# A change to a kernel

A Trainium2 kernel in raw Bass. Each change is traced through the code before it is run; then its result is given, and at the end why.

## The inputs

From the reference program:

~~~python
D_MODEL = 1024
BATCH = 1
SEQ = 2048
DEPTH = 1
D_MIX = D_MODEL
D_HYENA = D_MIX // 2
D_POOL = D_MIX - D_HYENA
HYENA_ORDER = 2
SHORT_CONV = 3
FILTER_EMB = 33
FILTER_HIDDEN = 64
FILTER_INNER = 2
DECAY_TARGET = 1e-2
FAST_DECAY_PCT = 0.3
SLOW_DECAY_PCT = 1.5
POOL_WINDOWS = (2, 4, 8, 16)
N_POOL_GROUPS = len(POOL_WINDOWS)
POOL_GROUP = D_POOL // N_POOL_GROUPS
D_HY_STREAMS = (HYENA_ORDER + 1) * D_HYENA
D_IN_PROJ = D_HY_STREAMS + D_HYENA + 2 * D_POOL
DEEPNORM_ALPHA = (2.0 * DEPTH) ** 0.25
DEEPNORM_BETA = (8.0 * DEPTH) ** -0.25
LN_EPS = 1e-5
kernel_name = "hybrid_hyena_pool_adaln_deepnorm_encoder"
_drawn_inputs = setup_inputs
def setup_inputs(seed: int = 0) -> dict:
    key = jax.random.key(seed)
    ks = jax.random.split(key, 21)
    f32 = jnp.float32
    def nrm(k, shape, scale):
        return jax.random.normal(k, shape, f32) * scale
    n = DEPTH
    return {
        "x": nrm(ks[0], (BATCH, SEQ, D_MODEL), 1.0),
        "c": nrm(ks[1], (BATCH, D_MODEL), 1.0),
        "w_ada": nrm(ks[2], (n, D_MODEL, 3 * D_MODEL), 0.5 * D_MODEL ** -0.5),
        "b_ada": nrm(ks[3], (n, 3 * D_MODEL), 0.02),
        "w_in": nrm(ks[4], (n, D_MODEL, D_IN_PROJ), D_MODEL ** -0.5),
        "b_in": nrm(ks[5], (n, D_IN_PROJ), 0.02),
        "conv_w": nrm(ks[6], (n, SHORT_CONV, D_HY_STREAMS), SHORT_CONV ** -0.5),
        "conv_b": nrm(ks[7], (n, D_HY_STREAMS), 0.02),
        "filt_w1": nrm(ks[8], (n, FILTER_EMB, FILTER_HIDDEN), FILTER_EMB ** -0.5),
        "filt_b1": nrm(ks[9], (n, FILTER_HIDDEN), 0.1),
        "filt_w_inner": nrm(ks[10], (n, FILTER_INNER, FILTER_HIDDEN, FILTER_HIDDEN), FILTER_HIDDEN ** -0.5),
        "filt_b_inner": nrm(ks[11], (n, FILTER_INNER, FILTER_HIDDEN), 0.1),
        "filt_w_out": nrm(ks[12], (n, FILTER_HIDDEN, HYENA_ORDER * 2 * D_HYENA),
                          FILTER_HIDDEN ** -0.5 * (SEQ / 8.0) ** -0.5),
        "filt_freq": 1.0 + nrm(ks[13], (n, FILTER_HIDDEN), 0.1),
        "hyena_bias": nrm(ks[14], (n, HYENA_ORDER, D_HYENA), 1.0),
        "pool_w": nrm(ks[15], (n, N_POOL_GROUPS, POOL_GROUP, POOL_GROUP), POOL_GROUP ** -0.5),
        "pool_scale": 1.0 + nrm(ks[16], (n, D_POOL), 0.1),
        "w_out": nrm(ks[17], (n, D_MIX, D_MODEL), D_MIX ** -0.5 * DEEPNORM_BETA),
        "b_out": nrm(ks[18], (n, D_MODEL), 0.02),
        "ln_g": 1.0 + nrm(ks[19], (n, D_MODEL), 0.05),
        "ln_b": nrm(ks[20], (n, D_MODEL), 0.02),
    }
def setup_inputs(seed=0):
    import zlib
    import numpy as np
    out = dict(_drawn_inputs(seed))
    spreads = {}
    factors = {'b_in': 3.832, 'pool_scale': 8.0, 'b_out': 8.0, 'ln_b': 2.95}
    for name, (base, spread) in spreads.items():
        noise = np.random.default_rng([zlib.crc32(name.encode()), seed]).standard_normal(out[name].shape)
        drawn = base * np.exp(spread * noise) if base else spread * noise
        out[name] = jnp.asarray(drawn.astype(out[name].dtype))
    for name, factor in factors.items():
        out[name] = (out[name] * factor).astype(out[name].dtype)
    return out
~~~

## The kernel

This version passes the check below. Parts that the changes do not touch are left out, as marked.

~~~python
from contextlib import ExitStack
import math
import numpy as np
import concourse.bass as bass
from concourse import mybir
F32 = mybir.dt.float32
F32R = mybir.dt.float32r
ALU = mybir.AluOpType
ACT = mybir.ActivationFunctionType
P = 128
D = 1024
L = 2048
DH = 512
NF = 2 * L
KT = D // P
PROJ = 3 * DH + DH + 2 * DH
EMB, HID = 33, 64
GS = L // P
GF = NF // P
NU = 16
CH = 512
# ... lines 22 to 25 left out
PAD = 8
# ... lines 27 to 30 left out
def _hilo(a, axis):
    hi = _round12(a)
    lo = _round12(np.asarray(a, np.float64) - hi)
    return np.ascontiguousarray(np.stack([hi, lo], axis=axis))
def shape_tables():
# ... lines 36 to 47 left out
    w1s = _hilo(parts[0], 2)
    w1f = _hilo(np.stack(parts, 2), 3)
# ... lines 50 to 53 left out
    iw1 = _hilo(back, 3)
# ... lines 55 to 57 left out
    gen = np.block([[c, -s], [s, c]])
# ... lines 59 to 61 left out
    first = np.zeros((P, P))
    first[0:64, 0:32], first[0:64, 64:96] = np.cos(a0), -np.sin(a0)
    first[0:64, 64] = 1.0 - 2.0 * (n % 2)
    first[64:128, 32:64], first[64:128, 96:128] = np.cos(a32), -np.sin(a32)
    first_inv = first.T.copy()
    first_inv[0] *= 0.5
    first_inv[64] *= 0.5
    at_row = np.array([64 * i + 32 * (t2 // 16 % 2) + 16 * (t2 // 32) + t2 % 16 for i in range(2) for t2 in range(64)])
    side_by_side = np.array([2 * r + i for i in range(2) for r in range(64)])
    def of_filter(a):
        out = np.zeros_like(a)
# ... lines 73 to 88 stand in the diff
    bands = (EMB - 1) // 2
    w = f32(2.0 * math.pi / L) * np.arange(L, dtype=f32)[:, None]
    f = np.linspace(1e-4, bands - 1, bands, dtype=f32)[None, :]
    fw = (f * w).astype(np.float64)
    z = np.concatenate([t, np.cos(fw), -np.sin(fw)], axis=-1).astype(f32)
# ... lines 94 to 97 left out
    z2 = np.concatenate([grouped(z).reshape(L, EMB).T, grouped(z[::-1]).reshape(L, EMB).T], 0)
    dec = np.stack([grouped(dec), grouped(dec[::-1])], 2)
    edge = np.ones((4, 2, PAD))
    for gi, win in enumerate(WINDOWS):
        h = win // 2
        for i in range(h):
            edge[gi, 0, i] = win / (i + h)
        for i in range(h - 1):
            edge[gi, 1, PAD - 1 - i] = win / (1 + i + h)
# ... lines 107 to 114 stand in the diff
def laid_out(given):
    return {"t_xt": np.ascontiguousarray(given["x"][0].T),
            "t_win": np.ascontiguousarray(given["w_in"][0].reshape(KT, P, PROJ // P, P).transpose(2, 1, 0, 3))}
def mm3(nc, out, w, m, start, stop):
    nc.tensor.matmul(out, w[0], m[0], start=start, stop=False, skip_group_check=True)
    nc.tensor.matmul(out, w[0], m[1], start=False, stop=False, skip_group_check=True)
    return nc.tensor.matmul(out, w[1], m[0], start=False, stop=stop, skip_group_check=True)
def f32(ap):
    return ap.bitcast(F32)
def plain(eng, sem, value):
    eng.wait_ge(sem, value)
def after(eng, sem, count):
    if not (isinstance(count, int) and count <= 0):
        eng.wait_ge(sem, count)
U = 4
# ... lines 130 to 132 left out
def pipeline(eng, units, steps, peel=(0,)):
    bodies = units // U
    steps = [step if len(step) == 3 else (*step, 2) for step in steps]
    first = max(1, *(-(-(lag + start) // U) for _, lag, start in steps))
# ... lines 137 to 153 left out
class Scope:
# ... lines 155 to 163 left out
    def sb(self, name, shape, dt=F32):
        return self.ctx.enter_context(self.nc.sbuf_tensor(f"{self.tag}_{name}", shape, dt))
    def ps(self, name, shape):
        return self.ctx.enter_context(self.nc.psum_tensor(f"{self.tag}_{name}", shape, F32))
    def sem(self, name):
        self.semaphores.append(self.nc.alloc_semaphore(f"{self.tag}_{name}"))
        return self.semaphores[-1]
    def sems(self, name, n=2):
        return [self.sem(f"{name}{i}") for i in range(n)]
    def block(self):
        return self.ctx.enter_context(self.nc.Block())
def front(nc, t, hfil, wfil, tabs, scale1, shift, rows):
# ... lines 176 to 180 left out
    with Scope(nc, "net") as s:
# ... lines 182 to 200 left out
        zeroed, loaded, step, split_hi, split_lo, copied = (
            s.sem(n) for n in ("zeroed", "loaded", "step", "split_hi", "split_lo", "copied"))
        lin_done, arg_done, turn_done, fold_done, sin_done = (
            s.sems(n) for n in ("lin_done", "arg_done", "turn_done", "fold_done", "sin_done"))
        w_in, g_in = s.sems("w_in", KT), s.sems("g_in")
        wraw_in, whi_done, wlo_done = (s.sem(n) for n in ("wraw_in", "whi_done", "wlo_done"))
        c_loaded, b_loaded, silu_done, acc_done, sum_done, cols_done, gate_done, prod_done, rows_out = (
            s.sem(n) for n in ("c_loaded", "b_loaded", "silu_done", "acc_done", "sum_done", "cols_done",
# ... lines 209 to 212 left out
        def _(sp):
            sp.dma_start(feat[0:2 * EMB, :], t["t_z"][:, :]).then_inc(loaded, 16)
            with nc.allow_non_contiguous_dma(reason="columns of small vectors"):
                for half in range(2):
                    hs = slice(64 * half, 64 * half + 64)
                    for c, src in ((0, t["filt_b1"]), (3, t["filt_freq"])):
                        sp.dma_start(cols[hs, c:c + 1], src.rearrange("o p -> p o")).then_inc(loaded, 16)
                    sp.dma_start(cols[hs, 1:3], t["filt_b_inner"][0, :, :].rearrange("i p -> p i")).then_inc(loaded, 16)
            sp.wait_ge(zeroed, 1)
            for half in range(2):
                hs = slice(64 * half, 64 * half + 64)
# ... lines 224 to 230 left out
            wsrc = t["w_ada"][0, :, :].rearrange("(k p) n -> p k n", p=P)
            for q in range(2):
                cols_q = slice(2 * D + q * CH, 2 * D + (q + 1) * CH)
                sp.dma_start(wa[:, :, cols_q], wsrc[:, :, cols_q]).then_inc(g_in[q], 16)
            with nc.allow_non_contiguous_dma(reason="columns of small vectors"):
# ... lines 236 to 248 stand in the diff
            pool.wait_ge(zeroed, 1)
            nc.gpsimd.memset(ones[:, :], 1.0).then_inc(zeroed, 1)
            pool.wait_ge(whi_done, 1)
            nc.gpsimd.tensor_tensor(wfil[:, 1, :, :], wraw[:, :, :], f32(wfil[:, 0, :, :]),
                                    ALU.subtract).then_inc(wlo_done, 1)
            pool.wait_ge(wlo_done, 1)
        @block.tensor
        def _(pe):
            def layer_product(layer):
                src, k = (feat, 2 * EMB) if layer == 0 else (h[:, :, :].rearrange("p a b -> p (a b)"), P)
                for a in range(2):
                    if layer:
                        pe.wait_ge(sin_done[a], layer)
                    for c in range(2 * a, 2 * a + 2):
                        mm = nc.tensor.matmul(ps[:, c, :], wl[0:k, layer, :], src[0:k, c * CH:(c + 1) * CH],
                                              start=True, stop=True)
                    mm.then_inc(lin_done[a], 1)
            def gate_product(q):
                pe.wait_ge(g_in[q], 16)
                for k in range(KT):
                    mm = nc.tensor.matmul(ps_gate[0:1, q, :], c_silu[:, k:k + 1],
                                          wa[:, k, 2 * D + q * CH:2 * D + (q + 1) * CH], start=k == 0, stop=k == KT - 1)
                mm.then_inc(sum_done, 1)
# ... lines 272 to 280 left out
            for j in range(16):
                mm = nc.tensor.matmul(ps_cols[:, j:j + 1], acc[:, j * P:(j + 1) * P], ones[:, :], start=True, stop=True,
                                      skip_group_check=True)
            mm.then_inc(sum_done, 1)
        @block.vector
        def _(dve):
            def weigh(k):
                dve.wait_ge(w_in[k], 16)
                if k == 0:
                    dve.wait_ge(silu_done, 1)
                    nc.vector.tensor_scalar(acc[:, :], wa[:, 0, 0:2 * D], c_silu[:, 0:1], None,
                                            ALU.mult).then_inc(acc_done, 1)
                else:
                    dve.wait_ge(acc_done, k)
                    nc.vector.scalar_tensor_tensor(out=acc[:, :], in0=wa[:, k, 0:2 * D], scalar=c_silu[:, k:k + 1],
                                                   in1=acc[:, :], op0=ALU.mult, op1=ALU.add).then_inc(acc_done, 1)
            n = 0
            for layer in range(3):
                for a in range(2):
# ... lines 300 to 302 left out
                    nc.vector.tensor_scalar(arg[:, a, :], psf[:, a, :], cols[:, layer:layer + 1], cols[:, 3:4],
                                            ALU.add, ALU.mult).then_inc(arg_done[a], 1)
                weigh(3 * layer)
                for a in range(2):
                    dve.wait_ge(turn_done[a], 2 * layer + 2)
                    for c in (C1, C2):
                        nc.vector.scalar_tensor_tensor(out=arg[:, a, :], in0=turn[:, a, :], scalar=-c,
                                                       in1=arg[:, a, :], op0=ALU.mult, op1=ALU.add).then_inc(step, 1)
# ... lines 311 to 356 left out
        for step, lag in steps:
# ... lines 358 to 363 left out
def filter_stage1(nc, t, tabs, hfil, wfil, kseq):
    with Scope(nc, "fs1") as s:
        e0 = s.sb("e0", [1, P])
        bias = s.sb("bias", [1, 2, DH])
        tab = [s.sb(f"tab{b}", [P, 2, 2, P], F32R) for b in range(3)]
        dec = [s.sb(f"dec{b}", [P, 2, DH]) for b in range(3)]
        kf = [s.sb(f"k{b}", [P, 2, DH]) for b in range(3)]
# ... lines 371 to 379 left out
        stored = s.sems("stored", 4)
        block = s.block()
        N = 2 * GS
        @block.sync
        def _(sp):
# ... lines 385 to 394 left out
            def store(n):
                sp.wait_ge(evac_done[n % 2], n // 2 + 1)
                sp.dma_start(group_rows(kseq[n % 2], n // 2), xo[n % 4][:, :, :]).then_inc(stored[n % 4], 16)
# ... lines 398 to 408 left out
        def _(pe):
            def gen(n):
# ... lines 411 to 413 left out
                for part, (a, b) in enumerate(((0, 0), (0, 1), (1, 0))):
                    for h in range(2):
                        hs = slice(64 * h, 64 * h + 64)
                        mm = nc.tensor.matmul(gen_ps[r][:, h, :], hfil[hs, a, g, :], wfil[hs, b, o, :],
                                              start=part == 0, stop=part == 2 and (g > 0 or h == 1), skip_group_check=True)
                if g == 0:
                    mm = nc.tensor.matmul(gen_ps[r][:, 0, :], e0[:, :], bias[0:1, o, :], start=False, stop=True,
                                          skip_group_check=True)
                mm.then_inc(gen_done[r], 1)
            def stage1(n):
# ... lines 424 to 427 left out
                for h in range(2):
                    for part, (a, m) in enumerate(((0, khi), (0, klo), (1, khi))):
                        for jj in range(2):
                            js = slice(64 * jj, 64 * jj + 64)
                            mm = nc.tensor.matmul(s1_ps[r][:, jj, :], tab[g % 3][js, h, a, :], m[r3][js, h, :],
                                                  start=h == 0 and part == 0, stop=h == 1 and part == 2,
                                                  skip_group_check=True)
# ... lines 435 to 463 left out
            def evac(n):
                act.wait_ge(s1_done[n % 2], n // 2 + 1)
                after(act, stored[n % 4], 16 * (n // 4))
                nc.scalar.activation(xo[n % 4][:, :, :], s1_ps[n % 2][:, :, :], ACT.Copy).then_inc(evac_done[n % 2], 1)
# ... lines 468 to 511 left out
        n, c, b, bank = q // 4, q % 4, q // 4 % 2, q % 2
# ... lines 513 to 535 left out
    def conv(self, dve, n, step, count, done, parts=1):
# ... lines 537 to 539 left out
        rows = [[self.row[:, PAD - 1 + i:PAD - 1 + i + L].rearrange("p (a j g) -> p j a g", j=parts, g=L // 32 // parts)[:, j]
                 for j in range(parts)] for i in range(3)]
# ... lines 542 to 556 left out
        self.nc, self.pj, self.first, self.base = nc, pj, first, base
# ... lines 558 to 571 left out
        j, use = part % 2, 2 * i + part // 2
# ... lines 573 to 576 left out
        src = self.pj.cv[:, 0:L].rearrange("p (q g) -> p g q", g=GS)
# ... lines 578 to 580 left out
    def read(self, act, i, part):
        j, use = part % 2, 2 * i + part // 2
        act.wait_ge(self.tr_done[j], use + 1)
        after(act, self.st_stored[j], 16 * use)
        self.nc.scalar.activation(self.st[j][:, :, :], self.px[j][:, :], ACT.Copy).then_inc(self.tr_read[j], 1)
    def store(self, sp, vx, i, part):
        j, use = part % 2, 2 * i + part // 2
        sp.wait_ge(self.tr_read[j], use + 1)
        col = P * (self.base + i)
        sp.dma_start(vx[:, 4 * part:4 * part + 4, col:col + P], self.st[j][:, :, :]).then_inc(self.st_stored[j], 16)
# ... lines 591 to 595 left out
        self.nc, self.pj, self.first, self.base = nc, pj, first, base
# ... lines 597 to 607 left out
        q, b, use = 4 * (self.first + 2 * i + 1) + c, c % 2, 2 * i + c // 2
# ... lines 609 to 620 left out
    def store(self, sp, g2, i, c):
        b, use = c % 2, 2 * i + c // 2
        sp.wait_ge(self.g2_done[b], use + 1)
        cols = slice(c * CH, (c + 1) * CH)
        sp.dma_start(g2[self.base + i, :, cols], self.pj.cv[:, cols]).then_inc(self.g2_stored, 16)
# ... lines 626 to 630 left out
def values_and_filters(nc, t, tabs, pj, scale1, shift, kseq, kfreq, vx):
    with Scope(nc, "p1") as s:
        tn = Turned(nc, s, pj, 0, 0)
        xt = [s.sb(f"xt{b}", [P, 2, CH]) for b in range(2)]
        xt += [pj.cv[:, 2 * b * CH:2 * (b + 1) * CH].rearrange("p (a c) -> p a c", a=2) for b in range(2)]
        gen = s.sb("gen", [P, 2, P], F32R)
        first = s.sb("first", [P, 2, P], F32R)
        a = [s.sb(f"a{b}", [P, 2, DH]) for b in range(3)]
        ahi = [s.sb(f"ahi{b}", [P, 2, DH], F32R) for b in range(2)]
        alo = [s.sb(f"alo{b}", [P, 2, DH], F32R) for b in range(2)]
        out = [s.sb(f"out{b}", [P, 2, DH]) for b in range(3)]
        ps = [s.ps(f"ps{b}", [P, 2, CH]) for b in range(2)]
        tabs_in, copied = s.sem("tabs_in"), s.sem("copied")
        xt_in, u_done, uhi_done, ulo_done = (s.sems(n, 4) for n in ("xt_in", "u_done", "uhi_done", "ulo_done"))
        a_in, stored = s.sems("a_in", 3), s.sems("stored", 3)
# ... lines 646 to 648 left out
        N = 2 * NU
# ... lines 650 to 652 left out
        turn_at = {step + 1 + part: (i, part) for step, i in conv_at.items() for part in range(4)}
        S = N + 7
# ... lines 655 to 666 left out
            def store(n):
                sp.wait_ge(even_out[n % 2], n // 2 + 1)
                sp.wait_ge(odd_out[n % 2], n // 2 + 1)
                sp.dma_start(pair_rows(kfreq[n // NU], n % NU), out[n % 3][:, :, :]).then_inc(stored[n % 3], 16)
# ... lines 671 to 745 left out
        def _(act):
# ... lines 747 to 755 left out
            def evac(n):
                act.wait_ge(mm_done[n % 2], n // 2 + 1)
                after(act, stored[n % 3], 16 * (n // 3))
                nc.scalar.activation(out[n % 3][:, 0, :], ps[n % 2][:, 0, :], ACT.Copy).then_inc(even_out[n % 2], 1)
# ... lines 760 to 776 left out
        def _(dve):
# ... lines 778 to 797 left out
            def evac(n):
                dve.wait_ge(mm_done[n % 2], n // 2 + 1)
                after(dve, stored[n % 3], 16 * (n // 3))
                nc.vector.tensor_copy(out[n % 3][:, 1, :], ps[n % 2][:, 1, :]).then_inc(odd_out[n % 2], 1)
# ... lines 802 to 816 left out
def signal_stage1(nc, tabs, pj, vx, xseq, g2):
    with Scope(nc, "p2") as s:
# ... lines 819 to 822 left out
        tab = [s.sb(f"tab{b}", [P, 2, P], F32R) for b in range(3)]
        xo = [s.sb(f"xo{b}", [P, 2, DH]) for b in range(3)]
        ps = [s.ps(f"ps{b}", [P, 2, CH]) for b in range(2)]
        z_in, tab_in, stored = (s.sems(n, 3) for n in ("z_in", "tab_in", "stored"))
        hi_done, lo_done, mm_done, out0, out1 = (s.sems(n) for n in ("hi_done", "lo_done", "mm_done", "out0", "out1"))
        block = s.block()
        first = 16
        S = GS + 6
        chunk_at = {2 * c + 1: c for c in range(8)}
        @block.sync
        def _(sp):
# ... lines 834 to 839 left out
            def store(n):
                sp.wait_ge(out0[n % 2], n // 2 + 1)
                sp.wait_ge(out1[n % 2], n // 2 + 1)
                sp.dma_start(group_rows(xseq, n), xo[n % 3][:, :, :]).then_inc(stored[n % 3], 16)
# ... lines 844 to 856 left out
            for b in range(3):
                sp.wait_ge(stored[b], 16 * len(range(b, GS, 3)))
# ... lines 859 to 866 left out
        def _(pe):
            def unit(n):
# ... lines 869 to 873 left out
                for part, (w, m) in enumerate(((0, zhi), (0, zlo), (1, zhi))):
                    for jj in range(2):
                        js = slice(64 * jj, 64 * jj + 64)
                        mm = nc.tensor.matmul(ps[r][:, jj, :], tab[n % 3][js, w, :], m[r][js, :],
                                              start=part == 0, stop=part == 2, skip_group_check=True)
                mm.then_inc(mm_done[r], 1)
# ... lines 880 to 886 left out
        def _(act):
            def high(n):
                act.wait_ge(z_in[n % 3], 16 * (n // 3) + 16)
                after(act, mm_done[n % 2], n // 2)
                nc.scalar.activation(zhi[n % 2][:, :], z[n % 3][:, :], ACT.Copy).then_inc(hi_done[n % 2], 1)
            def evac(n):
                act.wait_ge(mm_done[n % 2], n // 2 + 1)
                after(act, stored[n % 3], 16 * (n // 3))
                nc.scalar.activation(xo[n % 3][:, 0, :], ps[n % 2][:, 0, :], ACT.Copy).then_inc(out0[n % 2], 1)
# ... lines 896 to 907 left out
        def _(dve):
            def low(n):
                dve.wait_ge(hi_done[n % 2], n // 2 + 1)
                after(dve, mm_done[n % 2], n // 2)
                nc.vector.tensor_tensor(zlo[n % 2][:, :], z[n % 3][:, :], f32(zhi[n % 2][:, :]),
                                        ALU.subtract).then_inc(lo_done[n % 2], 1)
            def evac(n):
                dve.wait_ge(mm_done[n % 2], n // 2 + 1)
                after(dve, stored[n % 3], 16 * (n // 3))
                nc.vector.tensor_copy(xo[n % 3][:, 1, :], ps[n % 2][:, 1, :]).then_inc(out1[n % 2], 1)
            for step in range(S):
                if step < GS:
                    low(step)
                if 0 <= step - 2 < GS:
                    evac(step - 2)
                c = due(chunk_at, step - 2)
                if c is not None and c == 3:
                    gt.conv(dve, 0)
                if c is not None and c >= 4:
                    gt.gate(dve, 0, c - 4)
def spectrum_product(nc, tag, tabs, t, pj, xseq, kfreq, bseq, first, vx=None, g2=None):
# ... lines 929 to 952 stand in the diff
        conv_at = {4 * i + 5: i for i in range(4)}
        turn_at = {4 * i + 6 + part // 2: i for i in range(4) for part in (0, 2)}
        @block.sync
        def _(sp):
            def load_a(n):
# ... lines 958 to 989 stand in the diff
                    if step - 2 in turn_at:
                        i = turn_at[step - 2]
                        for part in range(4):
                            if 4 * i + 6 + part // 2 == step - 2:
                                tn.store(sp, vx, i, part)
                if gt and 0 <= step - 3 < 16 and (step - 3) % 8 >= 4:
                    gt.store(sp, g2, (step - 3) // 8, (step - 3) % 4)
            sp.wait_ge(stored, 16 * NU)
            if tn:
                tn.finish(sp, 4)
            if gt:
# ... lines 1001 to 1041 stand in the diff
                    fwd(step)
                if step < 16:
                    pj.half_chunk(pe, q0 + step, 0)
                if 0 <= step - 1 < NU:
                    inv(step - 1)
                if step < 16:
                    pj.half_chunk(pe, q0 + step, 1)
                if tn and step in turn_at:
                    i = turn_at[step]
                    for part in range(4):
                        if 4 * i + 6 + part // 2 == step:
                            tn.turn(pe, i, part)
# ... lines 1054 to 1082 stand in the diff
                        tn.to_row(act, c // 4, c % 4)
                    elif c % 8 < 4:
# ... lines 1085 to 1117 stand in the diff
                if gt and 0 <= c < 16:
                    if c % 8 == 3:
# ... lines 1120 to 1129 stand in the diff
        x = [s.sb(f"x{b}", [P, 2, DH]) for b in range(2)]
        xhi = s.sb("xhi", [P, 2, DH], F32R)
        xlo = s.sb("xlo", [P, 2, DH], F32R)
        x1 = [s.sb(f"x1{b}", [P, DH]) for b in range(2)]
        z = [s.sb(f"z{b}", [P, DH]) for b in range(2)]
# ... lines 1135 to 1141 left out
        xhi_done, xlo_done = s.sem("xhi_done"), s.sem("xlo_done")
        x_in, x1_in, itab_in, ftab_in, inv_done, z_done, zhi_done, zlo_done, fwd_done, out0, out1, stored = (
            s.sems(n) for n in ("x_in", "x1_in", "itab_in", "ftab_in", "inv_done", "z_done", "zhi_done", "zlo_done",
                                "fwd_done", "out0", "out1", "stored"))
        block = s.block()
        q0 = 40
        S = GS + 7
        chunk_at = {2 * c + 1: c for c in range(8)}
        @block.sync
        def _(sp):
            def load_inv(n):
                if n < GS:
# ... lines 1154 to 1157 left out
                    sp.dma_start(f32(itab[r][:, :, :, :]), tabs["iw1"][n, :, :, :, :]).then_inc(itab_in[r], 16)
                    after(sp, z_done[r], n // 2)
                    sp.dma_start(x1[r][:, :], vx[:, n, DH:2 * DH]).then_inc(x1_in[r], 16)
            def load_fwd(n):
                if n < GS:
                    r = n % 2
                    after(sp, fwd_done[r], n // 2)
                    sp.dma_start(f32(ftab[r][:, :, :]), tabs["w1s"][n, :, :, :]).then_inc(ftab_in[r], 16)
            def store(n):
                r, used = n % 2, n // 2
                sp.wait_ge(out0[r], used + 1)
                sp.wait_ge(out1[r], used + 1)
                sp.dma_start(group_rows(xseq, n), xo[r][:, :, :]).then_inc(stored[r], 16)
# ... lines 1171 to 1187 left out
            for b in range(2):
                sp.wait_ge(stored[b], 16 * GS // 2)
            gt.finish(sp, 1)
        @block.gpsimd
        def _(pool):
            def zlow(n):
# ... lines 1194 to 1196 left out
                nc.gpsimd.tensor_tensor(zlo[r][:, :], z[r][:, :], f32(zhi[r][:, :]),
                                        ALU.subtract).then_inc(zlo_done[r], 1)
# ... lines 1199 to 1205 left out
        def _(pe):
            def inv(n):
# ... lines 1208 to 1211 left out
                for m in range(2):
                    mm = mm3(nc, z_ps[r][:, :], (itab[r][:, m, 0, :], itab[r][:, m, 1, :]),
                             (xhi[:, m, :], xlo[:, m, :]), m == 0, m == 1)
                mm.then_inc(inv_done[r], 1)
            def fwd(n):
# ... lines 1217 to 1221 left out
                for part, (w, m) in enumerate(((0, zhi), (0, zlo), (1, zhi))):
                    for jj in range(2):
                        js = slice(64 * jj, 64 * jj + 64)
                        mm = nc.tensor.matmul(s_ps[r][:, jj, :], ftab[r][js, w, :], m[r][js, :],
# ... lines 1226 to 1238 left out
        def _(act):
# ... lines 1240 to 1249 left out
            def evac(n):
                r, used = n % 2, n // 2
                act.wait_ge(fwd_done[r], used + 1)
                after(act, stored[r], 16 * used)
                nc.scalar.activation(xo[r][:, 0, :], s_ps[r][:, 0, :], ACT.Copy).then_inc(out0[r], 1)
# ... lines 1255 to 1268 left out
        def _(dve):
# ... lines 1270 to 1280 left out
            def evac(n):
                r, used = n % 2, n // 2
                dve.wait_ge(fwd_done[r], used + 1)
                after(dve, stored[r], 16 * used)
                nc.vector.tensor_copy(xo[r][:, 1, :], s_ps[r][:, 1, :]).then_inc(out1[r], 1)
# ... lines 1286 to 1422 left out
def last_inverse(nc, t, tabs, bseq, rows, g2, ya, gate_bias, whl):
    with Scope(nc, "fin") as s:
# ... lines 1425 to 1427 left out
        tab = [s.sb(f"tab{b}", [P, 2, 2, P], F32R) for b in range(4)]
# ... lines 1429 to 1437 left out
        hi_done, lo_done, mm_done, y_done, w_in, w_scaled, whi_done, wlo_done = (
            s.sems(n) for n in ("hi_done", "lo_done", "mm_done", "y_done", "w_in", "w_scaled", "whi_done", "wlo_done"))
# ... lines 1440 to 1485 left out
        def _(act):
# ... lines 1487 to 1493 left out
            def evac(n):
                r = n % 2
                act.wait_ge(mm_done[r], n // 2 + 1)
                after(act, tr_done[r], n // 2)
                nc.scalar.activation(z[r][:, :], z_ps[r][:, :], ACT.Copy).then_inc(z_done[r], 1)
# ... lines 1499 to 1534 left out
def output_norm(nc, t, ya, yp, whl, gate_bias, out):
    with Scope(nc, "out") as s:
        yb = s.sb("yb", [P, 4, L])
        yhi = [s.sb(f"yhi{b}", [P, KT, P], F32R) for b in range(2)]
        ylo = [s.sb(f"ylo{b}", [P, KT, P], F32R) for b in range(2)]
# ... lines 1540 to 1551 left out
        x_in, hi_done, lo_done, mm_done, step, skip_done, sum_done, var_done, root_done, norm_done, scaled, o_done, stored = (
# ... lines 1553 to 1556 left out
        def _(sp):
# ... lines 1558 to 1560 left out
            def load(it, b):
# ... lines 1562 to 1564 left out
                src = t["x"][0, row:row + P, :] if isinstance(it, int) else t["x"][0, bass.ds(row, P), :]
# ... lines 1566 to 1571 left out
            def store(it, b):
                r, used = at(it, b, 2)
                sp.wait_ge(o_done[r], used + 1)
                row = P * (U * it + b)
                dst = out[0, row:row + P, :] if isinstance(it, int) else out[0, bass.ds(row, P), :]
                sp.dma_start(dst, o[r][:, :]).then_inc(stored[r], 16)
# ... lines 1578 to 1582 left out
        def _(pe):
            def unit(it, b):
                r, used = at(it, b, 2)
                after(pe, sum_done[r], used)
                for part in range(2):
                    pe.wait_ge(lo_done[r], 2 * used + part + 1)
                    for h in range(2):
                        cols = slice(h * CH, (h + 1) * CH)
                        for k in range(4 * part, 4 * part + 4):
                            mm = mm3(nc, ps[r][:, h, :], (yhi[r][:, k, :], ylo[r][:, k, :]),
# ... lines 1593 to 1614 left out
        def _(pool):
# ... lines 1616 to 1618 left out
            for n in range(GS):
# ... lines 1620 to 1622 left out
                nc.gpsimd.tensor_tensor(o[b][:, :], res[b][:, :], ln_g[:, :], ALU.mult).then_inc(scaled[b], 1)
                pool.wait_ge(scaled[b], it + 1)
                nc.gpsimd.tensor_tensor(o[b][:, :], o[b][:, :], ln_b[:, :], ALU.add).then_inc(o_done[b], 1)
        @block.vector
        def _(dve):
            def low(it, b):
# ... lines 1629 to 1632 left out
                nc.vector.tensor_tensor(ylo[r][:, 0:4, :], ya[:, :, cols],
                                        f32(yhi[r][:, 0:4, :]), ALU.subtract).then_inc(lo_done[r], 1)
                dve.wait_ge(hi_done[r], 2 * used + 2)
                nc.vector.tensor_tensor(ylo[r][:, 4:8, :], yb[:, :, cols],
                                        f32(yhi[r][:, 4:8, :]), ALU.subtract).then_inc(lo_done[r], 1)
            def skip(it, b):
# ... lines 1639 to 1641 left out
                nc.vector.scalar_tensor_tensor(out=res[r][:, :], in0=x[r][:, :], scalar=ALPHA, in1=gate_bias[:, :],
                                               op0=ALU.mult, op1=ALU.add).then_inc(skip_done[r], 1)
            def norm(it, b):
# ... lines 1645 to 1654 left out
                nc.vector.tensor_tensor(res[r][:, :], ps[r][:, :, :].rearrange("p a b -> p (a b)"), res[r][:, :],
                                        ALU.add).then_inc(sum_done[r], 1)
# ... lines 1657 to 1665 left out
                then(nc.vector.tensor_tensor(sm[r][:, 2:3], sm[r][:, 2:3], sm[r][:, 1:2], ALU.mult))
                then(nc.vector.tensor_scalar(sm[r][:, 2:3], sm[r][:, 2:3], -0.5, 1.5, ALU.mult, ALU.add))
                then(nc.vector.tensor_tensor(sm[r][:, 3:4], sm[r][:, 2:3], sm[r][:, 1:2], ALU.mult))
                assert done[0] == STEPS
                nc.vector.tensor_scalar(res[r][:, :], res[r][:, :], mv[r][:, 0:1], sm[r][:, 3:4],
                                        ALU.subtract, ALU.mult).then_inc(norm_done[r], 1)
            pipeline(dve, GS, [(low, 0), (skip, 0), (norm, 1)])
def encoder_layer(nc, t, out):
# ... lines 1674 to 1676 left out
    kfreq = scratch("kfreq", [2, NF, DH])
    xseq = [scratch(f"xseq{o}", [NF, DH]) for o in range(2)]
    bseq = [scratch(f"bseq{o}", [NF, DH]) for o in range(2)]
    vx = scratch("vx", [P, GS, 2 * DH])
    g2 = scratch("g2", [4, P, L])
# ... lines 1682 to 1688 stand in the diff
        with (nc.sbuf_tensor("hfil", [P, 2, GS, P], F32R, side="right") as hfil,
              nc.sbuf_tensor("wfil", [P, 2, 2, DH], F32R, side="right") as wfil):
            front(nc, t, hfil, wfil, tabs, scale1, shift, rows)
            filter_stage1(nc, t, tabs, hfil, wfil, kseq)
        with Scope(nc, "prj") as u:
            pj = Projection(nc, t, u)
            values_and_filters(nc, t, tabs, pj, scale1, shift, kseq, kfreq, vx)
            signal_stage1(nc, tabs, pj, vx, xseq[0], g2)
            spectrum_product(nc, "p3", tabs, t, pj, xseq[0], kfreq[0], bseq[0], 6, vx=vx)
            between_orders(nc, tabs, pj, vx, bseq[0], xseq[1], g2)
            spectrum_product(nc, "p5", tabs, t, pj, xseq[1], kfreq[1], bseq[1], 12, g2=g2)
            pooling(nc, t, pj, yp)
        with (nc.sbuf_tensor("ya", [P, 4, L], F32, side="right") as ya,
              nc.sbuf_tensor("gate_bias", [P, D], F32, side="right") as gate_bias,
              nc.sbuf_tensor("whl", [P, 2, KT, D], F32R, side="right") as whl):
            last_inverse(nc, t, tabs, bseq[1], rows, g2, ya, gate_bias, whl)
# ... lines 1705 to 1723 left out
~~~

## The check

Each version is built for the chip and then run in the instruction-level simulator with its race detector on. The run must end, and the outputs must be finite and agree with the reference within bounds. A version can fail by a data race, a semaphore race, a deadlock, NaN or inf, wrong values, a read of memory that it has not written, or a refusal by the build. The simulator fills memory that was never written with NaN and refuses most reads of bytes that still belong to an earlier tile.

## Change 1, to the kernel above

~~~diff
--- before.py
+++ after.py
@@ -73,16 +73,14 @@
         out[np.ix_(at_row, side_by_side)] = a
         return out
     def forward(mats):
-        out = np.zeros((P, 4, P))
+        out = np.zeros((P, 2, P))
         for i in range(2):
-            for o in range(2):
-                out[at_row, 2 * i + o, 64 * i:64 * i + 64] = mats[i][:, 64 * o:64 * o + 64]
+            out[at_row, i, :] = mats[i]
         return out
     def backward(mats):
         out = np.zeros((P, 2, P))
         for i in range(2):
-            for o in range(2):
-                out[64 * o:64 * o + 64, i, at_row] = mats[o][64 * i:64 * i + 64, :]
+            out[:, i, at_row] = mats[i]
         return out
     f32 = np.float32
     t = np.linspace(0.0, 1.0, L, dtype=f32)[:, None]
@@ -107,8 +105,7 @@
     return {
         "t_w1f": w1f, "t_w1s": w1s, "t_iw1": iw1,
         "t_kgen": _hilo(of_filter(gen), 1), "t_kfirst": _hilo(of_filter(first), 1),
-        "t_f0": _hilo(forward((first, gen)), 2), "t_f1": _hilo(forward((gen, gen)), 2),
-        "t_i0": _hilo(backward((first_inv, gen.T)), 2), "t_i1": _hilo(backward((gen.T, gen.T)), 2),
+        "t_fwd": _hilo(forward((first, gen)), 2), "t_inv": _hilo(backward((first_inv, gen.T)), 2),
         "t_z": np.ascontiguousarray(z2), "t_decay": np.ascontiguousarray(dec),
         "t_edge": np.ascontiguousarray(edge, f32), "t_eye": np.eye(P, dtype=f32),
     }
@@ -236,13 +233,13 @@
                 sp.dma_start(b_cols[:, :], t["b_ada"][0, 0:2 * D].rearrange("(k p) -> p k", p=P)).then_inc(b_loaded, 16)
             sp.dma_start(b_gate[:, :], t["b_ada"][:, 2 * D:3 * D]).then_inc(b_loaded, 16)
             sp.dma_start(b_out[:, :], t["b_out"]).then_inc(b_loaded, 16)
-            for name in ("w1f", "kgen", "kfirst", "f0", "f1", "i0", "i1"):
+            for name in ("w1f", "kgen", "kfirst", "fwd", "inv"):
                 sp.dma_start(tabs[name], t["t_" + name]).then_inc(copied, 16)
             sp.wait_ge(prod_done, 1)
             sp.wait_ge(gate_done, 1)
             sp.dma_start(rows, gate[:, :, :]).then_inc(rows_out, 16)
             sp.wait_ge(rows_out, 16)
-            sp.wait_ge(copied, 7 * 16)
+            sp.wait_ge(copied, 5 * 16)
         @block.gpsimd
         def _(pool):
             nc.gpsimd.memset(wl[:, :, :], 0.0).then_inc(zeroed, 1)
@@ -929,24 +926,25 @@
     with Scope(nc, tag) as s:
         tn = Turned(nc, s, pj, first, 4) if vx is not None else None
         gt = Gated(nc, s, pj, first, 2) if g2 is not None else None
-        fwd_tab = s.sb("fwd", [P, 4, 2, P], F32R)
-        inv_tab = [s.sb(f"inv{b}", [P, 2, 2, P], F32R) for b in range(2)]
+        fwd_tab = s.sb("fwd", [P, 2, 2, P], F32R)
+        inv_tab = s.sb("inv", [P, 2, 2, P], F32R)
         a = [s.sb(f"a{b}", [P, 2, DH]) for b in range(2)]
         ahi = s.sb("ahi", [P, 2, DH], F32R)
         alo = s.sb("alo", [P, 2, DH], F32R)
-        kf = [s.sb(f"kf{b}", [P, 2, DH]) for b in range(2)]
+        k_re = [s.sb(f"k_re{b}", [P, 2, DH]) for b in range(2)]
+        k_im = s.sb("k_im", [P, 2, DH])
         y = s.sb("y", [P, 2, DH])
-        by_im = s.sb("by_im", [P, 2, DH])
+        us = s.sb("us", [P, 2, DH])
         yhi = s.sb("yhi", [P, 2, DH], F32R)
         ylo = s.sb("ylo", [P, 2, DH], F32R)
         out = s.sb("out", [P, 2, DH])
         u_ps = s.ps("u", [P, 2, CH])
         b_ps = s.ps("b", [P, 2, CH])
-        f_in, i_in, real_bins = s.sem("f_in"), s.sem("i_in"), s.sem("real_bins")
-        a_in, k_in = s.sems("a_in"), s.sems("k_in")
-        ahi_done, alo_done, u_done, mul_done, y_done, yhi_done, ylo_done, b_done, out_done, stored = (
-            s.sem(n) for n in ("ahi_done", "alo_done", "u_done", "mul_done", "y_done", "yhi_done",
-                               "ylo_done", "b_done", "out_done", "stored"))
+        f_in, i_in, kim_in, real_bins = s.sem("f_in"), s.sem("i_in"), s.sem("kim_in"), s.sem("real_bins")
+        a_in, kre_in = s.sems("a_in"), s.sems("kre_in")
+        ahi_done, alo_done, u_done, swap_done, straight_done, turn_done, y_done, yhi_done, ylo_done, b_done, out_done, stored = (
+            s.sem(n) for n in ("ahi_done", "alo_done", "u_done", "swap_done", "straight_done", "turn_done", "y_done",
+                               "yhi_done", "ylo_done", "b_done", "out_done", "stored"))
         block = s.block()
         q0 = 4 * first
         S = NU + 8
@@ -958,32 +956,38 @@
                 if n < NU:
                     after(sp, alo_done, n - 1)
                     sp.dma_start(a[n % 2][:, :, :], pair_rows(xseq, n)).then_inc(a_in[n % 2], 16)
-            def load_k(n):
+            def k_rows(n, o):
+                return kfreq[256 * n:256 * n + 256, :].rearrange("(i r o) c -> o r i c", i=2, o=2)[o]
+            def load_k_re(n):
                 if n < NU:
-                    after(sp, mul_done, 2 * n - 2)
-                    src = kfreq[256 * n:256 * n + 256, :].rearrange("(p i) c -> p i c", i=2)
-                    sp.dma_start(kf[n % 2][:, :, :], src).then_inc(k_in[n % 2], 16)
+                    after(sp, straight_done, n - 1)
+                    for h in range(2):
+                        sp.dma_start(k_re[n % 2][64 * h:64 * h + 64, :, :], k_rows(n, 0)).then_inc(kre_in[n % 2], 16)
+            def load_k_im(n):
+                if n < NU:
+                    after(sp, turn_done, n)
+                    for h in range(2):
+                        sp.dma_start(k_im[64 * h:64 * h + 64, :, :], k_rows(n, 1)).then_inc(kim_in, 16)
             def store(n):
                 sp.wait_ge(out_done, n + 1)
                 sp.dma_start(pair_rows(bseq, n), out[:, :, :]).then_inc(stored, 16)
-            sp.dma_start(f32(fwd_tab[:, :, :, :]), tabs["f0"][:, :, :, :]).then_inc(f_in, 16)
+            sp.dma_start(f32(fwd_tab[:, :, :, :]), tabs["fwd"][:, :, :, :]).then_inc(f_in, 16)
             load_a(0)
-            load_k(0)
-            for b in range(2):
-                sp.dma_start(f32(inv_tab[b][:, :, :, :]), tabs[f"i{b}"][:, :, :, :]).then_inc(i_in, 16)
+            load_k_re(0)
+            load_k_im(0)
             load_a(1)
-            load_k(1)
+            sp.dma_start(f32(inv_tab[:, :, :, :]), tabs["inv"][:, :, :, :]).then_inc(i_in, 16)
+            load_k_re(1)
             if tn:
                 sp.dma_start(tn.eye[:, :], t["t_eye"][:, :]).then_inc(tn.eye_in, 16)
-            sp.wait_ge(u_done, 1)
-            sp.dma_start(f32(fwd_tab[:, :, :, :]), tabs["f1"][:, :, :, :]).then_inc(f_in, 16)
-            for step in range(S):
+            for step in range(S):
+                if step < NU:
+                    load_k_re(step + 2)
+                    load_k_im(step + 1)
+                if 0 <= step - 1 < NU:
+                    store(step - 1)
                 if step < NU:
                     load_a(step + 2)
-                if 0 <= step - 2 < NU:
-                    store(step - 2)
-                if step < NU:
-                    load_k(step + 2)
                     if step % 4 == 2:
                         pj.load_w(sp, first + step // 4 + 2)
                 if tn:
@@ -1001,41 +1005,36 @@
                 gt.finish(sp, 2)
         @block.gpsimd
         def _(pool):
+            def add(n):
+                pool.wait_ge(turn_done, n + 1)
+                nc.gpsimd.tensor_tensor(y[:, :, :], y[:, :, :], us[:, :, :], ALU.add).then_inc(y_done, 1)
             for n in range(S):
                 if n < NU:
-                    pool.wait_ge(mul_done, 2 * n + 2)
-                    if n == 0:
-                        pool.wait_ge(real_bins, 2)
-                    nc.gpsimd.tensor_tensor(y[:, 0, :], y[:, 0, :], by_im[:, 1, :], ALU.subtract).then_inc(y_done, 1)
-                    nc.gpsimd.tensor_tensor(y[:, 1, :], y[:, 1, :], by_im[:, 0, :], ALU.add).then_inc(y_done, 1)
+                    add(n)
                     if n % 4 == 1:
                         pj.split_w(pool, first + n // 4 + 1)
         @block.tensor
         def _(pe):
             def fwd(n):
                 pe.wait_ge(alo_done, n + 1)
-                after(pe, mul_done, 2 * n)
-                if n < 2:
-                    pe.wait_ge(f_in, 16 * n + 16)
-                for o in range(2):
-                    for i in range(2):
-                        k = 2 * i + o
-                        mm = mm3(nc, u_ps[:, o, :], (fwd_tab[:, k, 0, :], fwd_tab[:, k, 1, :]),
-                                 (ahi[:, i, :], alo[:, i, :]), i == 0, i == 1)
+                after(pe, swap_done, 2 * n)
+                after(pe, straight_done, n)
+                if n == 0:
+                    pe.wait_ge(f_in, 16)
+                for i in range(2):
+                    k = 0 if n == 0 and i == 0 else 1
+                    mm = mm3(nc, u_ps[:, i, :], (fwd_tab[:, k, 0, :], fwd_tab[:, k, 1, :]),
+                             (ahi[:, i, :], alo[:, i, :]), True, True)
                 mm.then_inc(u_done, 1)
             def inv(n):
                 pe.wait_ge(ylo_done, n + 1)
                 after(pe, out_done, n)
                 if n == 0:
-                    pe.wait_ge(i_in, 32)
-                tab = inv_tab[1 if n else 0]
+                    pe.wait_ge(i_in, 16)
                 for i in range(2):
-                    for part, (w, m) in enumerate(((0, yhi), (0, ylo), (1, yhi))):
-                        for o in range(2):
-                            rows = slice(64 * o, 64 * o + 64)
-                            mm = nc.tensor.matmul(b_ps[:, o, :], tab[rows, i, w, :], m[rows, i, :],
-                                                  start=i == 0 and part == 0, stop=i == 1 and part == 2,
-                                                  skip_group_check=True)
+                    k = 0 if n == 0 and i == 0 else 1
+                    mm = mm3(nc, b_ps[:, i, :], (inv_tab[:, k, 0, :], inv_tab[:, k, 1, :]),
+                             (yhi[:, i, :], ylo[:, i, :]), True, True)
                 mm.then_inc(b_done, 1)
             for step in range(S):
                 if step < NU:
@@ -1054,29 +1053,28 @@
         @block.scalar
         def _(act):
             def ahigh(n):
-                act.wait_ge(a_in[n % 2], 16 * (n // 2) + 16)
-                after(act, u_done, n)
-                nc.scalar.activation(ahi[:, :, :], a[n % 2][:, :, :], ACT.Copy).then_inc(ahi_done, 1)
+                if n < NU:
+                    act.wait_ge(a_in[n % 2], 16 * (n // 2) + 16)
+                    after(act, u_done, n)
+                    nc.scalar.activation(ahi[:, :, :], a[n % 2][:, :, :], ACT.Copy).then_inc(ahi_done, 1)
+            def swap(n):
+                act.wait_ge(u_done, n + 1)
+                after(act, y_done, n)
+                nc.scalar.activation(us[0:64, :, :], u_ps[64:128, :, :], ACT.Copy, scale=-1.0).then_inc(swap_done, 1)
+                nc.scalar.activation(us[64:128, :, :], u_ps[0:64, :, :], ACT.Copy).then_inc(swap_done, 1)
             def yhigh(n):
-                act.wait_ge(y_done, 2 * n + 2)
+                act.wait_ge(y_done, n + 1)
                 after(act, b_done, n)
                 nc.scalar.activation(yhi[:, :, :], y[:, :, :], ACT.Copy).then_inc(yhi_done, 1)
             def evac(n):
                 act.wait_ge(b_done, n + 1)
                 after(act, stored, 16 * n)
                 nc.scalar.activation(out[:, :, :], b_ps[:, :, :], ACT.Copy).then_inc(out_done, 1)
+            ahigh(0)
             for step in range(S):
                 if step < NU:
-                    ahigh(step)
-                if 0 <= step - 2 < NU:
-                    evac(step - 2)
-                if 0 <= step - 1 < NU:
-                    yhigh(step - 1)
-                if tn and step - 1 in turn_at:
-                    i = turn_at[step - 1]
-                    for part in range(4):
-                        if 4 * i + 6 + part // 2 == step - 1:
-                            tn.read(act, i, part)
+                    swap(step)
+                    ahigh(step + 1)
                 c = step - 1
                 if 0 <= c < 16:
                     if tn:
@@ -1085,33 +1083,49 @@
                         gt.to_row(act, c // 8, c % 4)
                     else:
                         gt.silu(act, c // 8, c % 4)
+                if 0 <= step - 1 < NU:
+                    evac(step - 1)
+                if tn and step - 1 in turn_at:
+                    i = turn_at[step - 1]
+                    for part in range(4):
+                        if 4 * i + 6 + part // 2 == step - 1:
+                            tn.read(act, i, part)
+                if step < NU:
+                    yhigh(step)
         @block.vector
         def _(dve):
             def alow(n):
-                dve.wait_ge(ahi_done, n + 1)
-                after(dve, u_done, n)
-                nc.vector.tensor_tensor(alo[:, :, :], a[n % 2][:, :, :], f32(ahi[:, :, :]), ALU.subtract).then_inc(alo_done, 1)
+                if n < NU:
+                    dve.wait_ge(ahi_done, n + 1)
+                    after(dve, u_done, n)
+                    nc.vector.tensor_tensor(alo[:, :, :], a[n % 2][:, :, :], f32(ahi[:, :, :]),
+                                            ALU.subtract).then_inc(alo_done, 1)
             def ylow(n):
                 dve.wait_ge(yhi_done, n + 1)
                 after(dve, b_done, n)
                 nc.vector.tensor_tensor(ylo[:, :, :], y[:, :, :], f32(yhi[:, :, :]), ALU.subtract).then_inc(ylo_done, 1)
-            def multiply(n):
+            def straight(n):
                 dve.wait_ge(u_done, n + 1)
-                dve.wait_ge(k_in[n % 2], 16 * (n // 2) + 16)
+                dve.wait_ge(kre_in[n % 2], 32 * (n // 2) + 32)
                 after(dve, ylo_done, n)
-                nc.vector.tensor_tensor(y[:, :, :], u_ps[:, :, :], kf[n % 2][:, 0:1, :].broadcast_to([P, 2, DH]),
-                                        ALU.mult).then_inc(mul_done, 1)
-                after(dve, y_done, 2 * n)
-                nc.vector.tensor_tensor(by_im[:, :, :], u_ps[:, :, :], kf[n % 2][:, 1:2, :].broadcast_to([P, 2, DH]),
-                                        ALU.mult).then_inc(mul_done, 1)
                 if n == 0:
-                    dve.wait_ge(mul_done, 2)
-                    nc.vector.tensor_copy(y[0:1, 1, :], by_im[0:1, 1, :]).then_inc(real_bins, 1)
+                    dve.wait_ge(kim_in, 32)
+                    nc.vector.tensor_copy(k_re[0][64:65, 0, :], k_im[64:65, 0, :]).then_inc(real_bins, 1)
                     dve.wait_ge(real_bins, 1)
-                    nc.vector.memset(by_im[0:1, :, :], 0.0).then_inc(real_bins, 1)
+                    nc.vector.memset(k_im[0:1, 0, :], 0.0).then_inc(real_bins, 1)
+                    nc.vector.memset(k_im[64:65, 0, :], 0.0).then_inc(real_bins, 1)
+                    dve.wait_ge(real_bins, 3)
+                nc.vector.tensor_tensor(y[:, :, :], u_ps[:, :, :], k_re[n % 2][:, :, :], ALU.mult).then_inc(straight_done, 1)
+            def turned(n):
+                dve.wait_ge(swap_done, 2 * n + 2)
+                dve.wait_ge(kim_in, 32 * n + 32)
+                nc.vector.tensor_tensor(us[:, :, :], us[:, :, :], k_im[:, :, :], ALU.mult).then_inc(turn_done, 1)
+            alow(0)
             for step in range(S):
                 if step < NU:
-                    alow(step)
+                    straight(step)
+                    turned(step)
+                    alow(step + 1)
                 c = step - 2
                 if tn and step in conv_at:
                     tn.conv(dve, conv_at[step])
@@ -1120,10 +1134,8 @@
                         gt.conv(dve, c // 8)
                     elif c % 8 >= 4:
                         gt.gate(dve, c // 8, c % 4)
-                if 0 <= step - 1 < NU:
-                    ylow(step - 1)
                 if step < NU:
-                    multiply(step)
+                    ylow(step)
 def between_orders(nc, tabs, pj, vx, bseq, xseq, g2):
     with Scope(nc, "p4") as s:
         gt = Gated(nc, s, pj, 10, 1)
@@ -1682,7 +1694,7 @@
     yp = scratch("yp", [4, P, L])
     rows = scratch("rows", [2, D])
     tabs = {n: scratch("own_" + n, list(t["t_" + n].shape))
-            for n in ("w1f", "w1s", "iw1", "kgen", "kfirst", "f0", "f1", "i0", "i1")}
+            for n in ("w1f", "w1s", "iw1", "kgen", "kfirst", "fwd", "inv")}
     with Scope(nc, "all") as s:
         scale1 = s.sb("scale1", [P, KT])
         shift = s.sb("shift", [P, KT])
~~~

### Trace

1. The diff, hunk by hunk.
- `forward`, `backward`: each table now holds two full matrices, (first, gen) and (first_inv, gen.T).
- Table dict: `t_fwd` and `t_inv` replace f0, f1, i0, i1.
- `front`: five table copies, `copied` waited at 5 * 16.
- `spectrum_product` buffers: `fwd_tab` [P,2,2,P], one `inv_tab`, `k_re` twice, `k_im`, `us` in place of `by_im`; semaphores `kim_in`, `kre_in`, `swap_done`, `straight_done`, `turn_done`.
- Sync: `load_k_re`, `load_k_im`, two DMAs each; no reload of `fwd_tab`; store lag 2 becomes 1.
- GpSimd: one add `y += us`.
- Tensor: `fwd` and `inv` write one bank per `i`, each a closed group.
- Scalar: new `swap` reads `u_ps`, writes `us`; new loop order.
- Vector: `straight`, `turned` replace `multiply`; new loop order.
- Scratch names follow the tables.

2. Table copies. Five names give 5 x 16 = 80 on `copied`, which matches `sp.wait_ge(copied, 5 * 16)`. `t_fwd` has shape [P,2,2,P] after `_hilo(..., 2)`, the shape of `fwd_tab`. `f_in` and `i_in` each get one DMA and are waited at 16.

3. Space. In SBUF per partition, `fwd_tab` drops from 4 KiB to 2 KiB, the inverse tables from 4 KiB to 2 KiB, and `k_im` adds 4 KiB. Net growth is 0. PSUM tensors are unchanged: `u_ps` is 2 x 512 fp32, two banks.

4. Who touches `u_ps` after `fwd(n)`? Before the change only VectorE read it. Now there are two readers.
- ScalarE `swap(n)`: `act.wait_ge(u_done, n + 1)`, `after(act, y_done, n)`, then reads `u_ps[64:128, :, :]` and `u_ps[0:64, :, :]`. Together these cover both banks and all four quadrants.
- VectorE `straight(n)`: `dve.wait_ge(u_done, n + 1)`, `kre_in`, `after(dve, ylo_done, n)`, then `tensor_tensor(y, u_ps[:, :, :], k_re...)`, both banks, all partitions.

Does any wait order the two reads? `straight` holds no wait on `swap_done`. That wait stands in `turned`, which VectorE runs after `straight`. `swap` holds no wait on `straight_done` for the same n.

Trip n = 0: `swap(0)` needs only `u_done >= 1`, since `after` with count 0 emits nothing. `straight(0)` needs `u_done >= 1`, `kre_in[0] >= 32`, `kim_in >= 32`, `real_bins >= 3`. The two DMA semaphores come from the sync queue with no prior wait on ScalarE. `real_bins` comes from VectorE itself. No chain leads from `swap(0)` to `straight(0)` or back.

Trip n = 5: `swap(5)` waits `u_done >= 6`, `y_done >= 5`. `straight(5)` waits `u_done >= 6`, `kre_in[1] >= 96`, `ylo_done >= 5`. `ylow(4)` follows `yhigh(4)`, which ScalarE issues in step 4, before `swap(5)`. `y_done >= 5` follows `turned(4)`, which VectorE issues before `straight(5)`. Both engines are therefore released by `u_done >= 6`, with nothing between them. Trip n = 15 has the same form, with `u_done >= 16`.

The Trainium skill, "PSUM — Partial Sum Buffer", states that two different engines on one bank and quadrant at once raise a collision error, a ScalarE read against a VectorE read included, and that colliding readers mostly get wrong data. The unchanged evacuations keep the engines apart by bank: ScalarE takes `ps[..][:, 0, :]` and VectorE takes `ps[..][:, 1, :]`. Here both take both banks. The finding is an unordered PSUM bank conflict, present from trip 0 of the scope "p3".

5. Overwrite of `u_ps`. `fwd(n)` waits `swap_done >= 2n` and `straight_done >= n`, both readers of trip n-1. For n = 1 these are 2 and 1, which the code reaches. This side is closed.

6. `us`. `swap(n)` writes after `y_done >= n`, so `add(n-1)` has read it. `turned(n)` waits `swap_done >= 2n + 2`; only ScalarE increments it, twice per trip. `add(n)` waits `turn_done >= n + 1`. The two halves 0:64 and 64:128 cover all partitions before the first read.

7. `y`. `straight(n)` writes after `ylo_done >= n`, which follows `yhi_done >= n`. `add(n)` reads `y` after `turn_done >= n + 1` and has no wait on `straight_done`. The order rests on VectorE, whose queue the same PSUM page calls strict FIFO; `turned` is issued after `straight`. Whether that alone fixes completion of the write is a lesser question than step 4.

8. Filter loads. `load_k_re(2)` waits `straight_done >= 1`, so the wait at `kre_in[0] >= 32` has passed before the count moves to 64. `load_k_im(1)` waits `turn_done >= 1`, after `kim_in >= 32` was met by both waits. Each wait value is the full count of all DMAs then in flight: 32, 64, up to 512 for `kim_in`. The memsets on `k_im[0:1]` and `k_im[64:65]` finish before `turned(0)` through `real_bins >= 3`. `k_rows` has shape [64, 2, DH], the shape of each half.

9. Deadlock, printed waits only. Sync step 1 issues `load_k_re(3)` (needs `straight(1)`), `load_k_im(2)` (needs `turned(1)`), `store(0)` (needs `evac(0)`). `turned(1)` needs `swap(1)`, `fwd(1)` and `load_k_im(1)` from step 0. `fwd(1)` needs `alow(1)`, issued in VectorE step 0 after `ahigh(1)`. `evac(0)` needs `inv(0)`, which needs `ylow(0)` at the end of VectorE step 0, after `yhigh(0)`. `evac(1)` waits `stored >= 16` from `store(0)`, issued in sync step 1. No cycle shows. The waits inside `Projection`, `Turned` and `Gated` are partly left out.

10. Operands. `swap` is a ScalarE copy from PSUM partitions 64:128 to SBUF partitions 0:64; the Trainium skill does not say that ScalarE refuses differing start partitions. `straight` has one PSUM input. `turned` and `add` have two SBUF inputs that start at partition 0, and GpSimd touches no PSUM. Each `mm3` group opens its own bank with `start=True`.

11. Values. With U split as real rows 0:64 and imaginary rows 64:128, `y` gives Ur·Kr and Ui·Kr, `us` gives -Ui·Ki and Ur·Ki, and the sum is the complex product. For n = 0, i = 0, row 64 takes the Nyquist factor copied from `k_im[64]`, which holds row r = 0, o = 1, and both imaginary factors are zeroed. `k_rows` row 128i + 2r + o matches `side_by_side`. The input rows use `at_row` as in `of_filter`. `pair_rows` is left out, so the match of `i` on the inverse output is not confirmed.

12. Weighing. The arithmetic and the semaphore counts hold on the printed lines. The missing order between `swap(n)` and `straight(n)` on the banks of `u_ps` exists on every schedule and is met at trip 0, before any output is compared. A build refusal of the partition shift in `swap` would come earlier, but nothing supports it. The forecast is a data race in the form of a PSUM bank conflict between ScalarE and VectorE.

Verdict before the run: it fails with a data race (chance of passing: 17 in 100).

### Result

The version failed with a data race.

~~~text
PsumBankConflict: PSUM bank conflict (core 0): DVE READ(p3_u) and the earlier Activation READ(p3_u) both use PSUM bank 4, partitions 0-31, and nothing orders them: the earlier instruction is Activation instruction #242 and engine DVE is only synchronized with Activation instructions through #240.
Prior Instruction I-5186 : ACT Activation out=[dt.float32@p3_us_set+65536:[[1024, 64], [1, 1024]]] in=[dt.float32@p3_u_set:[[1024, 64], [1, 1024]], 0, 1, 0] func=ActivationFunctionType.Copy  update:S[p3_swap_done]++1
Current Instruction I-5479 : DVE TensorTensor wait:S[p3_real_bins]>=3 out=[dt.float32@p3_y_set:[[1024, 128], [1, 1024]]] in=[dt.float32@p3_u_set:[[1024, 128], [1, 1024]], dt.float32@p3_k_re0_set:[[1024, 128], [1, 1024]]] op=AluOpType.mult  update:S[p3_straight_done]++1
~~~

## Trying a fix

Step 4 found this. `Activation instruction #242` is the second `swap(0)` copy, writing `us` at +65536 = 64 x 1024; I-5479 is `straight(0)`, waiting only `p3_real_bins` >= 3 last. A wait on `swap_done` in `straight` must order them; the later one in `turned` cannot.

~~~diff
--- before.py
+++ after.py
@@ -1106,4 +1106,5 @@
                 nc.vector.tensor_tensor(ylo[:, :, :], y[:, :, :], f32(yhi[:, :, :]), ALU.subtract).then_inc(ylo_done, 1)
             def straight(n):
+                dve.wait_ge(swap_done, 2 * n + 2)
                 dve.wait_ge(u_done, n + 1)
                 dve.wait_ge(kre_in[n % 2], 32 * (n // 2) + 32)
~~~

Both `swap(n)` copies increment `swap_done`, so 2n + 2 makes `straight(n)` read `u_ps` after both; `fwd(n + 1)` already waits for both readers. No cycle opens: `swap(n)` needs `u_done` and `y_done >= n`, both from earlier work. No memory or increments are added. Left risk: the order of `y` in `add` through the VectorE queue, and waits in the left-out classes. A pass is likely. Chance of passing: 84 in 100.

The patched version passed the check.

The run confirms that one wait in `straight` orders the two reads; the patched version was not run on a chip. It cures the fault and keeps the new tables. Either order of the two reads would satisfy the rule; the patch puts both `swap` copies first. "waiting only `p3_real_bins` >= 3" names the attached wait: `straight(0)` also waits for `u_done`, `kre_in` and `kim_in`. The forecast left the left-out classes open.

## Why change 1 failed

The deciding rule is in the Trainium skill, "PSUM — Partial Sum Buffer": two engines may not use one bank and quadrant at once, reads included. Before the change only VectorE read `u_ps`, so the waits between it and the matmuls were enough. A chip would be harmed too, with status 1004 and mostly wrong read data when the reads overlap.

The trace in hindsight. Step 4 decided it, by the real cause and at the right trip.

Step 10 left the partition shift in `swap` open; the version built and ran, so the build accepts it. Steps 9 and 11 rested partly on left-out lines (`Projection`, `Turned`, `Gated`, `pair_rows`). The patched version keeps the tables, `k_rows` and loop orders, which settles values and deadlock for that version in the simulator only.

Step 7 left open that `add` reads `y` with no wait on `straight_done`. The patched version still has only the wait on `turn_done` there and passes, so the check accepts the order through the VectorE queue.

To carry over. When a change gives a PSUM tensor a reader on a second engine, list the banks and quadrants that each engine reads and, where both read the same quadrant of one bank, look for a wait, or a chain of waits, between the two readers. A shared wait on the matmul's semaphore orders each reader against the writer, not against the other reader.
